# A change to a kernel

A Trainium2 kernel in Tile. Each change is traced through the code before it is run; then its result is given, and at the end why.

## The inputs

From the reference program:

~~~python
D_MODEL = 1024
BATCH = 1
SEQ = 1024
DEPTH = 1
GDN_HEADS = 4
GDN_HEAD_DIM = 128
GDN_WIDTH = GDN_HEADS * GDN_HEAD_DIM
GDN_CONV = 4
GDN_CHUNK = 64
DIL_HEADS = 8
DIL_HEAD_DIM = 64
DIL_WIDTH = DIL_HEADS * DIL_HEAD_DIM
DIL_PATTERNS = ((128, 1), (512, 4), (2048, 16))
BAND_BLOCK = 128
MIX_WIDTH = GDN_WIDTH + DIL_WIDTH
IN_COLS = 3 * GDN_WIDTH + GDN_WIDTH + 2 * GDN_HEADS + 3 * DIL_WIDTH
D_FF = 2816
FFN_CONV = 3
EPS = 1e-6
kernel_name = "hymba_gdn_dilated_convffn"
_drawn_inputs = setup_inputs
def setup_inputs(seed: int = 0) -> dict:
    key = jax.random.key(seed)
    ks = jax.random.split(key, 14)
    f32 = jnp.float32
    x = jax.random.normal(ks[0], (BATCH, SEQ, D_MODEL), f32)
    norm1_w = 1.0 + 0.02 * jax.random.normal(ks[1], (DEPTH, D_MODEL), f32)
    w_in = jax.random.normal(ks[2], (DEPTH, D_MODEL, IN_COLS), f32) * D_MODEL ** -0.5
    conv_qkv_w = jax.random.normal(ks[3], (DEPTH, GDN_CONV, 3 * GDN_WIDTH), f32) * GDN_CONV ** -0.5
    a_log = jnp.log(jax.random.uniform(ks[4], (DEPTH, GDN_HEADS), f32, 1.0, 16.0))
    dt = jnp.exp(jax.random.uniform(ks[5], (DEPTH, GDN_HEADS), f32, math.log(1e-3), math.log(1e-1)))
    dt_bias = dt + jnp.log(-jnp.expm1(-dt))
    gdn_norm_w = 1.0 + 0.02 * jax.random.normal(ks[6], (DEPTH, GDN_HEAD_DIM), f32)
    w_out = jax.random.normal(ks[7], (DEPTH, MIX_WIDTH, D_MODEL), f32) * MIX_WIDTH ** -0.5
    norm2_w = 1.0 + 0.02 * jax.random.normal(ks[8], (DEPTH, D_MODEL), f32)
    w_up = jax.random.normal(ks[9], (DEPTH, D_MODEL, 2 * D_FF), f32) * D_MODEL ** -0.5
    ffn_conv_w = jax.random.normal(ks[10], (DEPTH, FFN_CONV, 2 * D_FF), f32) * FFN_CONV ** -0.5
    w_down = jax.random.normal(ks[11], (DEPTH, D_FF, D_MODEL), f32) * D_FF ** -0.5
    final_norm_w = 1.0 + 0.02 * jax.random.normal(ks[12], (D_MODEL,), f32)
    return {"x": x, "norm1_w": norm1_w, "w_in": w_in, "conv_qkv_w": conv_qkv_w,
            "a_log": a_log, "dt_bias": dt_bias, "gdn_norm_w": gdn_norm_w, "w_out": w_out,
            "norm2_w": norm2_w, "w_up": w_up, "ffn_conv_w": ffn_conv_w, "w_down": w_down,
            "final_norm_w": final_norm_w}
def setup_inputs(seed=0):
    import zlib
    import numpy as np
    out = dict(_drawn_inputs(seed))
    spreads = {}
    factors = {'norm1_w': 3.633, 'gdn_norm_w': 6.476, 'norm2_w': 12.03, 'final_norm_w': 8.342}
    for name, (base, spread) in spreads.items():
        noise = np.random.default_rng([zlib.crc32(name.encode()), seed]).standard_normal(out[name].shape)
        drawn = base * np.exp(spread * noise) if base else spread * noise
        out[name] = __import__('jax').numpy.asarray(drawn.astype(out[name].dtype))
    for name, factor in factors.items():
        out[name] = (out[name] * factor).astype(out[name].dtype)
    return out
~~~

## The kernel

This version passes the check below. Parts that the changes do not touch are left out, as marked.

~~~python
import numpy as np
from contextlib import ExitStack
import concourse.bass as bass
import concourse.tile as tile
from concourse import mybir
F32 = mybir.dt.float32
F32R = mybir.dt.float32r
AF = mybir.ActivationFunctionType
OP = mybir.AluOpType
AX = mybir.AxisListType
PSUM = bass.MemoryType.PSUM
DRAM = bass.MemoryType.DRAM
P = 128
S = 1024
KT = 8
H = 4
NCH = 8
FT = 22
NEG = -1.0e30
APART = 0.5
KSLACK = 1.0
EPS = 1e-6
SLOTS = {"kT": 2, "kU": 2, "dv": 2, "dw": 2, "kt": 4, "uy": 5, "qa": 4, "ev": 2, "go": 2, "Xa": 7, "Xb": 9}
TURNS = {"kT*": ("kT", "kU"), "dv*": ("dv", "dw"), "X": ("Xa",) * 7 + ("Xb",) * 9}
HTAGS = ("kU", "kU", "dw", "dw", "kt", "kt", "kt", "kt", "uy", "uy", "uy", "uy", "uy", "qa", "qa", "qa", "qa",
# ... lines 26 to 28 left out
PTAGS = ("Xb",) * 9 + ("Xa",) * 2
TOKEN = "pe"
SLACK = 3.0
HOP = 0.5
ASLACK = 1.2
MSLACK = 1.5
PSLACK = 0.5
TSLACK = -1.0, -1.1
SSLACK = -1.0
URGENT = 400
VISITS = ((("a0",),), (("a1", "b0"),), (("a2", "b1"), ("c0",)), (("a3", "b2"), ("c1", "d0")),
          (("b3",), ("c2", "d1")), (("c3", "d2"),), (("d3",),))
VISITS = [[[(s[0], int(s[1])) for s in run] for run in visit] for visit in VISITS]
DENSE = ([("k", 3), ("V", 0), ("V", 1)] + [(c, h) for h in range(4) for c in "qv"]
         + [("a", p, i) for p in range(4) for i in range(2)] + [("z", h) for h in range(4)])
class Weave:
    def __init__(self):
        self.pe = 0.0
        self.free = {}
        self.ready = {}
        self.made = {}
        self.used = {}
        self.rings = {}
        self.streams = []
        self.done = set()
    def add(self, level, gen):
        self.streams.append([self.pe, level, len(self.streams), gen])
    def slot(self, tile, tag, bufs):
        ring = self.rings.setdefault(tag, [])
        name = tile.tensor.name
        self.ready[name] = self.used.get(ring[-bufs], 0.0) if len(ring) >= bufs else 0.0
        ring.append(name)
        return tile
    def slot_free(self, tag, bufs):
        ring = self.rings.get(tag, [])
        return self.used.get(ring[-bufs], 0.0) - self.pe if len(ring) >= bufs else 0.0
    def account(self, engine, us, outs, ins, lag):
        names = [a.tensor.name for a in outs + ins]
        free = max(self.free.get(engine, 0.0), self.pe)
        t = max([free] + [d.get(n, 0.0) for n in names for d in (self.ready, self.made)]) + us
        self.free[engine] = free + us
        for n in names:
            self.used[n] = max(self.used.get(n, 0.0), t + lag)
        for a in outs:
            self.ready[a.tensor.name] = t + lag
    def product(self, us, out, *ins):
        names = [a.tensor.name for a in ins] + [out.tensor.name]
        self.pe = max([self.pe] + [self.ready.get(n, 0.0) for n in names]) + us
        for n in names:
            self.used[n] = max(self.used.get(n, 0.0), self.pe + 0.25)
        self.made[out.tensor.name] = self.pe + 0.25
    def need(self, *tiles, slack=0.0):
        return max([0.0] + [self.ready.get(t.tensor.name, 0.0) for t in tiles]) - self.pe + slack
    def until(self, name):
        while name not in self.done:
            yield 0.3
# ... lines 85 to 102 left out
    def __init__(self, wv, eng, name, fixed, per, lag=0.28, first=None):
        self.args = wv, eng, name, fixed, per, lag, first
    def __getattr__(self, op):
        wv, eng, name, fixed, per, lag, first = self.args
        def call(*a, **kw):
            aps = [x for x in a + tuple(kw.values()) if hasattr(x, "tensor")]
            acc = [kw["accum_out"]] if "accum_out" in kw else []
            n = float(np.prod(aps[0].shape[1:]))
            us = 0.3 + 0.165 * n if kw.get("op") == OP.pow else fixed + per * n
            if "func" not in kw and acc and name == "scalar" and a[2] == AF.Square:
                us += 0.15
            wv.account(name, us, aps[:1] + acc, aps[1:], lag)
            if first is None:
                return getattr(eng, op)(*a, **kw)
            with first(offset=URGENT):
                return getattr(eng, op)(*a, **kw)
        return call
def hybrid_layer(tc, I, out):
    nc = tc.nc
    wv = Weave()
    ve = Engine(wv, nc.vector, "vector", 0.07, 0.00105)
    ac = Engine(wv, nc.scalar, "scalar", 0.12, 0.00085)
    uv = Engine(wv, nc.vector, "vector", 0.07, 0.00105, first=tc.high_priority)
    ua = Engine(wv, nc.scalar, "scalar", 0.12, 0.00085, first=tc.high_priority)
    po_ = Engine(wv, nc.gpsimd, "gpsimd", 0.15, 0.0021)
    sy = Engine(wv, nc.sync, "sync", 0.05, 0.00142, 2.2)
    sa = Engine(wv, nc.scalar, "actq", 0.05, 0.00142, 2.2)
    es = ExitStack()
    cp = es.enter_context(tc.tile_pool(name="cp", bufs=1))
    wp = es.enter_context(tc.tile_pool(name="wp", bufs=1))
    lp = es.enter_context(tc.tile_pool(name="lp", bufs=1))
    sp = es.enter_context(tc.tile_pool(name="sp", bufs=1))
    pp_ = es.enter_context(tc.tile_pool(name="pp", bufs=2, space=PSUM))
    dp = es.enter_context(tc.tile_pool(name="dp", bufs=1, space=DRAM))
    def tile_(pool, shape, dt, name, tag, bufs):
        return wv.slot(pool.tile(list(shape), dt, name=name, tag=tag, bufs=bufs), tag, bufs)
    turns = {}
    def A(name, tag, dt=F32, shape=(P, 1024)):
        if tag in TURNS:
            i = turns[tag] = turns.get(tag, -1) + 1
            tag = TURNS[tag][i % len(TURNS[tag])]
        return tile_(lp, shape, dt, name, tag, SLOTS[tag])
    def X(name, dt=F32R):
        return A(name, "X", dt)
    def const(name, shape, src=None):
        t = cp.tile(list(shape), F32, name=name)
        if src is not None:
            sy.dma_start(t, src)
        return t
    order = mybir.DependencyInfo(mybir.DependencyClass.NoSync, mybir.DependencyReason.DATA)
    def after(inst, anchor, reason="keeps a slot free until it is needed"):
        tc.add_manual_dep(inst.ins, anchor.ins.name, order, reason=reason)
    def mm(dst, lhs, rhs, us, start=True, stop=True, **kw):
        tc.stamp_issue_order_token(nc.tensor.matmul(dst, lhs, rhs, start=start, stop=stop, **kw).ins, TOKEN)
        wv.product(us, dst, lhs, rhs)
    def tp(dst, src, idt=None, us=0.11):
        tc.stamp_issue_order_token(nc.tensor.transpose(dst, src, ident if idt is None else idt).ins, TOKEN)
        wv.product(us, dst, src)
    def mm3(dst, lhs, rhs, first, last, **kw):
        us = 0.2135 * rhs[0].shape[-1] / 512
        mm(dst, lhs[0], rhs[0], us, first, False, **kw)
        mm(dst, lhs[0], rhs[1], us, False, False, **kw)
        mm(dst, lhs[1], rhs[0], us, False, last, **kw)
    last = {}
    def split(src, hi, lo):
        last["whi"] = ac.activation(hi, src, AF.Copy)
        return ve.tensor_tensor(lo, src, hi.bitcast(F32), op=OP.subtract)
    def raw_weight(src, n=1024):
        st = tile_(wp, [P, n], F32, "wst", "wst", 2)
        sy.dma_start(st, src)
        return st
    def weight(src, n=1024, st=None, spare=False):
        if st is None:
            st = raw_weight(src, n)
        hi = tile_(wp, [P, n], F32R, "whi", "whi", 2)
        lo = tile_(wp, [P, n], F32R, "wlo", "wlo", 2)
        if spare:
            ac.activation(hi, st, AF.Copy)
            po_.tensor_tensor(lo, st, hi.bitcast(F32), op=OP.subtract)
        else:
            split(st, hi, lo)
        return hi, lo
    def wk_by_halves(src):
        st = raw_weight(src)
        hi = tile_(wp, [P, 1024], F32R, "whi", "whi", 2)
        lo = tile_(wp, [P, 1024], F32R, "wlo", "wlo", 2)
        for h in range(2):
            sl = half(h)
            ua.activation(hi[:, sl], st[:, sl], AF.Copy)
            uv.tensor_tensor(lo[:, sl], st[:, sl], hi[:, sl].bitcast(F32), op=OP.subtract)
        return [t.rearrange("p (k m) -> p k m", k=KT) for t in (hi, lo)]
    def wk(src, st=None):
        return [t.rearrange("p (k m) -> p k m", k=KT) for t in weight(src, st=st)]
    n1 = const("n1", [P, KT])
    sa.dma_start(n1, I["n1"])
    mhalf = const("mhalf", [P, NCH])
    ve.memset(mhalf, -0.5)
    phalf = const("phalf", [P, NCH])
    ve.memset(phalf, 0.5)
    def rsqrt(dst, src, n):
        po_.tensor_tensor(dst, src, mhalf[:, :n], op=OP.pow)
    mixer = dp.tile([8, P, S], F32, name="mixer")
    mdram = dp.tile([H, 32, 1024], F32, name="mdram")
    gdram = dp.tile([NCH * H, P], F32, name="gdram")
    xdram = dp.tile([H, 32, 1024], F32, name="xdram")
    xtdram = dp.tile([H, 32, 1024], F32, name="xtdram")
    apark = dp.tile([4, 2, P, S], F32, name="apark")
    vpark = dp.tile([S, 512], F32, name="vpark")
    qpark = dp.tile([H, P, S], F32, name="qpark")
    atpark = dp.tile([H, P, S], F32, name="atpark")
    xpark = dp.tile([KT, P, S], F32, name="xpark")
    upark = dp.tile([FT, P, S], F32, name="upark")
    def bank(tag, name="ps"):
        return tile_(pp_, (P, 512), F32, name, tag, 2)
    def next_bank(tag, *tiles, slack=0.0):
        while max(wv.need(*tiles), wv.slot_free(tag, 2)) + slack > 1e-3:
            yield max(wv.need(*tiles), wv.slot_free(tag, 2)) + slack
        return bank(tag)
    def half(i):
        return slice(i * 512, i * 512 + 512)
    def v8(t):
        return t.rearrange("p (c t) -> p c t", c=NCH)
    warm = tile_(sp, [P, P], F32, "warm", "r1", 1)
    ve.memset(warm, 1.0)
    xs, xts = [], []
    acc = A("acc", "go")
    wk0 = []
    def split_x(xt, k, sl):
        hi, lo = xs[k]
        if k == 0:
            mid = sl.start + 256
            ve.tensor_scalar(hi[:, mid:sl.stop], xt[:, mid:sl.stop], n1[:, k:k + 1], None, op0=OP.mult)
            inst = ua.activation(hi[:, sl.start:mid], xt[:, sl.start:mid], AF.Copy, scale=n1[:, k:k + 1])
        else:
            inst = ua.activation(hi[:, sl], xt[:, sl], AF.Copy, scale=n1[:, k:k + 1])
        if k == 0:
            after(inst, his[0] if sl.start else whis[0], "in the order of arrival")
        if k == 1:
            after(inst, whis[1], "the weights come first")
        his[k:] = [inst]
        lo_of[0] = uv.scalar_tensor_tensor(lo[:, sl], xt[:, sl], n1[:, k:k + 1], hi[:, sl].bitcast(F32), op0=OP.mult,
                                           op1=OP.subtract)
    def split_first(src, hi, lo):
        whis.append(ua.activation(hi, src, AF.Copy))
        if len(whis) == 3:
            after(whis[2], his[1], "in the order of arrival")
        return uv.tensor_tensor(lo, src, hi.bitcast(F32), op=OP.subtract)
    his, los, lo_of, sqs, whis = [], [], [None], [], []
    def square(k, hi, lo):
        sq = A("sq", "qa")
        late = "the products wait for the splits first"
        after(ac.activation(sq, xts[k], AF.Square), hi, late)
        sqs.append(sq)
        if k == 1:
            after(ve.tensor_tensor(acc, sqs[0], sq, op=OP.add), lo, late)
        elif k > 1:
            after(ve.tensor_tensor(acc, acc, sq, op=OP.add), lo, late)
    for k in range(KT):
        xt = A("xt", ("kT*", "dv*")[k % 2])
        xts.append(xt)
        if k % 2 == 0:
            wst = tile_(wp, [P, 2, 384], F32, "wst", "wst", 2) if k < 4 else A("wst", "ev", shape=(P, 2, 384))
# ... lines 265 to 304 left out
    ve.tensor_scalar(gw2, gnw, 0.5, None, op0=OP.mult)
# ... lines 306 to 337 left out
    rstdB = const("rstdB", [P, S])
# ... lines 339 to 358 left out
    beta = sp.tile([P, NCH, H], F32, name="beta")
    gc = sp.tile([P, NCH, H], F32, name="gc")
    ngam = sp.tile([P, NCH, H], F32, name="ngam")
    ngc = sp.tile([P, NCH, H], F32, name="ngc")
    def gates():
# ... lines 364 to 372 left out
        pt = yield from next_bank("atr", barow)
# ... lines 374 to 378 left out
        ba = sp.tile([P, NCH, 8], F32, name="ba")
# ... lines 380 to 382 left out
        ve.tensor_scalar(beta, beta, 1.0, None, op0=OP.add)
        ve.reciprocal(beta, beta)
        zt = sp.tile([P, NCH, H], F32, name="zt")
        ve.tensor_tensor(zt, ba[:, :, H:], dtb[:, None, :].to_broadcast([P, NCH, H]), op=OP.add)
        az = sp.tile([P, NCH, H], F32, name="az")
        ac.activation(az, zt, AF.Abs)
        ac.activation(az, az, AF.Exp, scale=-1.0)
        ac.activation(az, az, AF.Ln, bias=1.0)
        ve.scalar_tensor_tensor(az, zt, 0.0, az, op0=OP.max, op1=OP.add)
        ea = sp.tile([P, H], F32, name="ea")
        ac.activation(ea, alog, AF.Exp)
        g = sp.tile([P, NCH, H], F32, name="g")
        ve.scalar_tensor_tensor(g, az, -1.0, ea[:, None, :].to_broadcast([P, NCH, H]), op0=OP.mult,
                                       op1=OP.mult)
        pt = yield from next_bank("atr", g)
# ... lines 398 to 407 left out
        wv.done.add("gates")
    def scaled(pair, name, by_class=False, tag="ev", t=None, hs=(0, 1)):
        if t is None:
            t = A(name, tag)
        for h in hs:
            sl = half(h)
            if by_class:
                ve.tensor_tensor(t[:, sl].rearrange("p (n c u) -> p n u c", n=4, c=4),
                                        pair[h].rearrange("p (n u c) -> p n u c", n=4, c=4),
                                        rstdB[:, sl].rearrange("p (n u c) -> p n u c", n=4, c=4), op=OP.mult)
            else:
                ve.tensor_tensor(t[:, sl], pair[h], rstdB[:, sl], op=OP.mult)
        return t
# ... lines 421 to 424 left out
        ac.activation(y, xr, AF.Copy, scale=gcw[:, j, 3:4])
# ... lines 426 to 434 left out
        klast.append(ve.scalar_tensor_tensor(y, xr, 1.0, y, op0=OP.add, op1=OP.mult))
        kends[j - 4] = th, klast[-1]
        return y
    def silu2(xr, name):
        y = A(name, "ev")
        ac.activation(y, xr, AF.Tanh, scale=0.5)
        ve.scalar_tensor_tensor(y, y, 1.0, xr, op0=OP.add, op1=OP.mult)
        return y
    def small(name, bufs=2):
        return tile_(sp, (P, NCH), F32, name, name, bufs)
    G = [dict() for _ in range(H)]
    T = {}
    gated = {}
    def first_keys():
        xr = [scaled(pst[2 * h:2 * h + 2], "xr", tag=("ev", "ev", "qa")[h]) for h in range(3)]
        for h in range(3):
            T["k", h] = conv_silu(xr[h], 4 + h, "kT", "kT*")
            wv.add(3, kprep(h))
            yield wv.need(T["k", h])
# ... lines 454 to 457 left out
        srcs, tiles = [], 0
# ... lines 459 to 468 left out
        def take():
            w = nxt.pop()
            i = place[0] = place[0] + 1
            if i < len(srcs):
                nxt.append(weight(None, st=raw.pop(), spare=i >= 17))
            if i + 1 < len(srcs):
                raw.append(raw_weight(srcs[i + 1]))
            return w
# ... lines 477 to 530 left out
    def tokens(src, dst, scale=None, ss=None):
        for hh in range(2):
            pt = yield from next_bank("atr", src)
            for c in range(4):
                i = 4 * hh + c
                tp(pt[:, c * P:(c + 1) * P], src[:, i * P:(i + 1) * P])
            if dst is not None and scale is None:
                ua.activation(dst[:, half(hh)], pt, AF.Copy)
            for c in range(4):
                i = 4 * hh + c
                if scale is not None:
                    ua.activation(dst[:, i * P:(i + 1) * P], pt[:, c * P:(c + 1) * P], AF.Copy,
                                         scale=scale[:, i:i + 1])
                if ss is not None:
                    sq = tile_(sp, [P, P], F32, "sq", ("osq", "w2", "w3", "r2", "r3", "w1", "r1", "w0")[i], 1)
                    ua.activation(sq, pt[:, c * P:(c + 1) * P], AF.Square, accum_out=ss[:, i:i + 1])
        return dst
    def kprep(h):
        d = G[h]
        kT = T["k", h]
        yield from wv.until("gates")
        yield wv.need(gc)
        dec = A("dec", ("dv", "dw")[h % 2])
        gend = small("gend")
        gel = small("gel")
        rows = gdram.rearrange("(c h) t -> h c t", h=H)[h]
        sy.dma_start(v8(dec), bass.AP(tensor=rows.tensor, offset=rows.offset, ap=[[0, P]] + list(rows.ap)))
        po_.affine_select(v8(dec), v8(dec), pattern=[[0, NCH], [1, P]], compare_op=OP.is_ge, fill=NEG,
                                base=0, channel_multiplier=-1)
        late = "the rows may come later than the keys"
        after(ve.tensor_copy(gel, v8(dec)[:, :, P - 1]), kends[h][1], late)
        def decays():
            for c in range(NCH):
                inst = ac.activation(v8(dec)[:, c, :], v8(dec)[:, c, :], AF.Exp, bias=ngc[:, c, h:h + 1])
                after(inst, kends[h][0], late)
                if h:
                    after(inst, last["whi"], "products wait for the weights first")
        if h == 0:
            decays()
        ve.tensor_tensor(gend, gel, gc[:, :, h], op=OP.subtract)
        eg = small("eg")
        ac.activation(eg, gend, AF.Exp)
        ge = small("ge", 4)
        ac.activation(ge, gel, AF.Exp)
        yield wv.need(kT, slack=SLACK + 1.5 * (h == 0))
        ssk = small("ssk")
        d["ktok"] = yield from tokens(kT, A("ktok", "kt"), None, ssk)
        if h:
            decays()
        ve.tensor_scalar(ssk, ssk, 4.0 * EPS, None, op0=OP.add)
        nk = small("nk", 4)
        po_.tensor_tensor(nk, ssk, phalf, op=OP.pow)
        bp = small("bp", 4)
        ve.reciprocal(bp, ssk)
        ve.tensor_tensor(bp, bp, beta[:, :, h], op=OP.mult)
        ke = small("ke", 4)
        ve.tensor_tensor(ke, bp, eg, op=OP.mult)
        um = A("um", "uy", shape=(P, NCH, P))
        for c0 in range(0, NCH, 4):
            pt = yield from next_bank("atr", slack=KSLACK * (c0 == h == 0))
            for c in range(4):
                cs = slice((c0 + c) * P, (c0 + c + 1) * P)
                mm(pt[:, c * P:(c + 1) * P], kT[:, cs], kT[:, cs], 0.215)
            for c in range(4):
                i = c0 + c
                ve.scalar_tensor_tensor(um[:, i, :], pt[:, c * P:(c + 1) * P], bp[:, i:i + 1],
                                               dec[:, i * P:(i + 1) * P], op0=OP.mult, op1=OP.mult)
        md = mdram[h].rearrange("(c r) (j i) -> r j c i", r=4, j=32)
        for r in range(4):
            b = slice(32 * r, 32 * r + 32)
            sy.dma_start(md[r], um[b, :, b])
        d.update(kT=kT, dec=dec, ge=ge, nk=nk, bp=bp, ke=ke, um=um)
        wv.done.add(("k", h))
        if all(("k", i) in wv.done for i in range(H)):
            forward_sub()
# ... lines 606 to 614 left out
        at = A("at", "qa", shape=(P, NCH, P))
# ... lines 616 to 628 left out
        d.update(rq=rq, gq=gq)
        wv.done.add(("q", h))
    def vprep(h, vT):
        yield from wv.until(("q", h))
        yield wv.need(vT, slack=SLACK)
        G[h]["vtok"] = yield from tokens(vT, A("vtok", ("dv", "dw")[h % 2]), G[h]["nk"])
        wv.done.add(("v", h))
# ... lines 636 to 643 left out
        po_.affine_select(xi, xi, pattern=[[1, 32], [-1, 32]], compare_op=OP.not_equal, fill=1.0, base=0,
                                channel_multiplier=0)
# ... lines 646 to 661 left out
        for pair in range(2):
# ... lines 663 to 676 left out
        w1, w2 = {}, {}
        def v3(b, n):
            return b[:, :NCH * n].rearrange("p (c j) -> p c j", c=NCH)
        def step_a(h, c, o):
            for a, b in halves:
                mm(o[b, c, :], yts[h][a, c, b], x64[h][a, c, 0:32], 0.016)
        def step_b(h, c, o):
            for a, b in halves:
                mm(o[a, c, :], w1[h][b, c, :], yts[h][b, c, b], 0.016)
            b = halves[0][1]
            mm(o[b, c, :], yts[h][b, c, b], w1[h][b, c, :], 0.016)
        def step_c(h, c, o):
            mm(o[up, c, :], yts[h][lo, c, up], x64[h][lo, c, :], 0.076)
        def step_d(h, c, o):
            mm(o[lo, c, :], w2[h][up, c, :], yts[h][up, c, up], 0.076)
        def move_a(h, o):
            w = w1[h] = tile_(sp, [P, NCH, 32], F32, "w1", "t2", 2)
            ac.activation(w[halves[0][1]], o[halves[0][1]], AF.Copy)
            ve.tensor_copy(w[halves[1][1]], o[halves[1][1]])
        def move_b(h, o):
            for a, b in halves:
                ac.activation(yts[h][a, :, b], o[a], AF.Copy, scale=-1.0)
            ve.tensor_scalar(x64[h][32:64, :, 0:32], o[32:64], -1.0, None, op0=OP.mult)
        def move_c(h, o):
            w = w2[h] = tile_(sp, [P, NCH, 64], F32, "w2", "t2", 2)
            ac.activation(w[up], o[up], AF.Copy)
        def move_d(h, o):
            ve.tensor_scalar(yts[h][lo, :, up], o[lo], -1.0, None, op0=OP.mult)
            G[h]["yt"] = yts[h]
            wv.done.add(("m", h))
# ... lines 707 to 723 left out
    def chain_load(h, s):
        t = A("qat", "go" if s == 1 and h < 2 else "qa", shape=(P, 2, 512))
        sy.dma_start(t[:, 0, :], qpark[h][:, half(s)])
        sy.dma_start(t[:, 1, :], atpark[h][:, half(s)])
        return t
    ct = []
    def chain(h):
# ... lines 731 to 734 left out
        kT, ktok, vtok, yt, ge, rq, gq, ke = [d[n] for n in ("kT", "ktok", "vtok", "yt", "ge", "rq", "gq", "ke")]
# ... lines 736 to 740 left out
        ms = small("ms", 4)
        tg = str(h)
        st = None
        for c in range(NCH):
# ... lines 745 to 756 left out
            else:
                yield wv.need(ps, st, slack=HOP)
                mm(ps[:, 0:P], kT[:, cs], st, 0.215)
                r = tile_(sp, [P, P], F32, "r", "r" + tg, 1)
                uv.scalar_tensor_tensor(r, ps[:, 0:P], ngam[:, c, h:h + 1], vtok[:, cs], op0=OP.mult, op1=OP.add)
                yield wv.need(r, slack=HOP)
            mm(ps[:, P:2 * P], yt[:, c, :], r, 0.215)
            w = tile_(sp, [P, P], F32, "w", "w" + tg, 1)
            if c < NCH - 1:
                wke = tile_(sp, [P, P], F32, "wke", "r" + tg, 1)
                uv.tensor_scalar(wke, ps[:, P:2 * P], ke[:, c:c + 1], None, op0=OP.mult)
            ua.activation(w, ps[:, P:2 * P], AF.Copy)
            if c < NCH - 1:
                yield wv.need(wke, slack=HOP)
                mm(ps[:, 2 * P:3 * P], ktok[:, cs], wke, 0.215)
                sn = sts[:, c % 2, :]
                if c == 0:
                    uv.tensor_copy(sn, ps[:, 2 * P:3 * P])
                else:
                    uv.scalar_tensor_tensor(sn, st, ge[:, c:c + 1], ps[:, 2 * P:3 * P], op0=OP.mult, op1=OP.add)
            yield wv.need(w, qa, slack=HOP)
            po = yield from next_bank("atr")
            if c:
                mm(po[:, P:2 * P], qT, st, 0.215)
            mm(po[:, :P], at, w, 0.215)
            ua.activation(vtok[:, cs], po[:, :P], AF.Copy, scale=rq[:, c:c + 1])
            if c:
                uv.scalar_tensor_tensor(vtok[:, cs], po[:, P:2 * P], gq[:, c:c + 1], vtok[:, cs], op0=OP.mult,
                                        op1=OP.add)
            if c < NCH - 1:
                st = sn
            if c % 4 == 3:
                osq = tile_(sp, [P, 4, P], F32, "osq", "t2", 2)
                hs = half(c // 4)
                ac.activation(osq.rearrange("p c d -> p (c d)"), vtok[:, hs], AF.Square)
                ve.tensor_reduce(out=ms[:, c - 3:c + 1], in_=osq, op=OP.add, axis=AX.X)
            wv.done.add(("c", h, c))
        ve.tensor_scalar(ms, ms, 1.0 / 128, EPS, op0=OP.mult, op1=OP.add)
        rsqrt(ms, ms, NCH)
        po_.tensor_tensor(v8(vtok), v8(vtok), ms[:, :, None].to_broadcast([P, NCH, P]), op=OP.mult)
        wv.add(1, finish(h, vtok))
    def finish(h, osb):
        for hh in range(2):
            pt = yield from next_bank("atr", osb)
            for c in range(4):
                i = 4 * hh + c
                tp(pt[:, c * P:(c + 1) * P], osb[:, i * P:(i + 1) * P])
            ot = tile_(sp, [P, 512], F32, "ot", "t2", 2)
            ac.activation(ot, pt, AF.Copy, scale=gw2)
            sy.dma_start(mixer[h][:, half(hh)], ot)
        wv.done.add(("o", h))
    def by_block(t):
        return t.rearrange("p (n c u) -> p n c u", n=NCH, c=4)
    def att_load(pi):
        qT, kT = [A(nm, "uy") for nm in ("qT", "kT")]
        for i, t in enumerate((qT, kT)):
            sy.dma_start(t, apark[pi, i])
        vn, vc = A("vn", "kt"), A("vc", "kt")
        cols = slice(pi * P, (pi + 1) * P)
        by_class = vpark.rearrange("(n u c) d -> c u n d", n=NCH, c=4)
        for c in range(4):
            sy.dma_start(v8(vn)[32 * c:32 * c + 32], by_class[c][:, :, cols])
        rows = vpark.rearrange("(b p c) d -> b p c d", b=2, c=4)
        for b in range(2):
            sy.dma_start(vc.rearrange("p (b c d) -> p b c d", b=2, c=4)[:, b], rows[b][:, :, cols])
        return qT, kT, vn, vc
    HALVES = (slice(0, 64), slice(64, 128))
    def attention():
        for h in range(2):
            yield from wv.until(("c", h, NCH - 1))
        mk = A("mk", "go", shape=(P, 448))
        sy.dma_start(mk, I["mk"])
        for h in range(H):
            yield from wv.until(("o", h))
        for g in range(2):
            yield from wv.until(("V", g))
        yield from wv.until(("a", 0, 1))
        cur = att_load(0)
        def scores(pair, slack):
            for it, tag in zip(pair, ("asc", "atr")):
                n = it["n"]
                it["k0"] = max(n - 1, 0) * P
                it["near"] = (n + 1) * P - it["k0"]
                it["far"] = max(n - 1, 0) * 32
                it["wd"] = it["far"] + it["near"]
                it["ps"] = [bank(tag) for _ in range(2)]
            yield wv.need(*pair[0]["ps"], slack=slack)
            yield wv.need(pair[0]["q"], pair[0]["k"])
            for it in pair:
                n, k0, far, wd = it["n"], it["k0"], it["far"], it["wd"]
                for e, er in enumerate(HALVES):
                    mm(it["ps"][e][:, far:wd], it["q"][er, n * P:(n + 1) * P], it["k"][er, k0:k0 + wd - far],
                       0.00085 * (wd - far))
            for it in pair:
                n, far = it["n"], it["far"]
                for c in range(4 if far else 0):
                    o = slice(32 * c, 32 * c + 32)
                    for e, er in enumerate(HALVES):
                        mm(it["ps"][e][o, :far].rearrange("p (n u) -> p n u", u=32),
                           it["q"][er, n * P + 32 * c:n * P + 32 * c + 32], by_block(it["k"])[er, :far // 32, c, :],
                           0.00022 * far, tile_position=(64 * e, 32 * c))
                softmax(it)
        def softmax(it):
            pss, wd = it.pop("ps"), it["wd"]
            sm = it["sm"] = A("sm", "dv*", shape=(P, 2, 512))
            mx = tile_(sp, [P, 4], F32, "mx", "mx", 4)
            mn, den = mx[:, :2], mx[:, 2:]
            for e in range(2):
                uv.tensor_tensor_reduce(out=sm[:, e, :wd], in0=pss[e][:, :wd], in1=mk[:, 448 - wd:], scale=-0.125,
                                        scalar=-NEG, op0=OP.add, op1=OP.min, accum_out=mn[:, e:e + 1])
            for e in range(2):
                ua.activation(sm[:, e, :wd], sm[:, e, :wd], AF.Exp, bias=mn[:, e:e + 1], scale=-1.0,
                              accum_out=den[:, e:e + 1])
            it["den"] = den
        def ready_to_turn(pair):
            return max(wv.need(it["sm"], slack=t) for it, t in zip(pair, TSLACK))
        def turn(pair):
            pts = A("pt", "dv*", shape=(P, 2, 2, 256))
            for b, (it, tag) in enumerate(zip(pair, ("asc", "atr"))):
                sm, near, far, u, den = it["sm"], it["near"], it["far"], it["u"], it["den"]
                nn, nf = near // P, -(-far // P)
                pt = it["pt"] = pts[:, b]
                pps = [bank(tag) for _ in range(2)]
                pvs = [pp.rearrange("p (e i t) -> p e i t", e=2, t=64) for pp in pps]
                for e in range(2):
                    for i in range(nn + nf):
                        o = far + i * P if i < nn else (i - nn) * P
                        for pv, rr in zip(pvs, HALVES):
                            tp(pv[:, e, i, :], sm[rr, e, o:o + P], ident[rr, rr], 0.055)
                copies = uv.tensor_copy, lambda dst, src: ua.activation(dst, src, AF.Copy)
                for pv, rr, copy in zip(pvs, HALVES, copies):
                    copy(pt.rearrange("p e (i t) -> p e i t", t=P)[:, :, :nn, rr], pv[:, :, :nn, :])
                    for i in range(nf):
                        rows = min(it["far"] - i * P, P)
                        copy(it["pb"][i][:rows, :, u, rr], pv[:rows, :, nn + i, :])
                rd = it["rd"] = tile_(sp, [P, P], F32, "rd", ("r0", "r1", "w0", "w1")[u], 1)
                uv.reciprocal(den, den)
                po_.tensor_copy(rd.rearrange("p (e d) -> p e d", e=2), den[:, :, None].to_broadcast([P, 2, 64]))
        def spread(pair):
            g = pair[0]["g"]
            yield wv.need(g["rb"], *[it["rd"] for it in pair])
            for it in pair:
                tp(g["rb"][:, it["u"] * P:(it["u"] + 1) * P], it["rd"])
            if pair[1]["u"] == 3:
                g["rT"] = tile_(sp, [P, 512], F32, "rT", "t2", 2)
                ac.activation(g["rT"], g["rb"], AF.Copy)
        def values(pair):
            po = pair[0]["g"]["po"]
            yield wv.need(po, pair[0]["pt"], slack=-PSLACK)
            for it in pair:
                u = it["u"]
                for i in range(it["near"] // P):
                    for e, er in enumerate(HALVES):
                        mm(po[er, u * P:(u + 1) * P], v8(it["vn"])[:, it["k0"] // P + i, er],
                           it["pt"][:, e, i * P:(i + 1) * P], 0.11, u == 0 and i == 0, False, skip_group_check=True)
        def merge_classes(g):
            vcv = g["vc"].rearrange("p (b c d) -> p b c d", b=2, c=4)
            po, hh = g["po"], g["hh"]
            yield wv.need(*g["pb"], slack=-PSLACK)
            parts = (((0, 128, 0), (1, 64, 2)) if hh else ((0, 64, 2),))
            for b, rows, u in parts:
                for c in range(4):
                    for e, er in enumerate(HALVES):
                        mm(po[er].rearrange("p (u t) -> p u t", u=4)[:, u:, 32 * c:32 * c + 32],
                           vcv[:rows, b, c, er], g["pb"][b][:rows, e, u:, 32 * c:32 * c + 32], 0.11 - 0.028 * u,
                           False, c == 3 and b == hh, skip_group_check=True)
        def give(g):
            po, hh = g["po"], g["hh"]
            oT = tile_(sp, [P, 512], F32, "oT", "t2", 2)
            by = [t.rearrange("p (n c u) -> p n c u", n=4, c=4) for t in (po, g["rT"])]
            ve.tensor_tensor(oT.rearrange("p (n u c) -> p n c u", n=4, c=4), *by, op=OP.mult)
            if g["pi"] < 3 or hh == 0:
                sy.dma_start(mixer[4 + g["pi"]][:, half(hh)], oT)
            else:
                last["oT"] = oT
            if hh == 1:
                wv.done.add(("o", 4 + g["pi"]))
        pipe = [None, None]
        def advance(pair):
            older, newer = pipe
            if newer is not None:
                yield ready_to_turn(newer)
            if older is not None:
                g = older[0]["g"]
                if older[0]["u"] == 0:
                    g.update(po=bank("ch"), rb=bank("ch"))
                yield from spread(older)
            if newer is not None:
                turn(newer)
            if older is not None:
                yield from values(older)
                if older[1]["u"] == 3:
                    yield from merge_classes(g)
                    give(g)
            if pair is not None:
                yield from scores(pair, 0.3 if older is None else SSLACK)
            pipe[:] = newer, pair
        for pi in range(4):
            q, k, vn, vc = cur
            for hh in range(2):
                if hh == 1 and pi < 3:
                    yield from wv.until(("a", pi + 1, 1))
                    cur = att_load(pi + 1)
                pb = [A("pb", "qa", shape=(P, 2, 4, P)) for _ in range(1 + hh)]
                if pi == 3 and hh == 1:
                    wv.done.add("last group")
                for rows, b in (((slice(96, 128), 0), (slice(32, 64), 1)) if hh else ((slice(32, 64), 0),)):
                    po_.memset(pb[b][rows, :, 0 if b < hh else 2, :], 0.0)
                g = dict(pb=pb, hh=hh, pi=pi, vc=vc)
                for u in (0, 2):
                    yield from advance([dict(n=4 * hh + i, u=i, q=q, k=k, vn=vn, pb=pb, g=g)
                                        for i in (u, u + 1)])
        for _ in range(2):
            yield from advance(None)
        wv.done.add("attention")
    ots = {}
    x1 = {}
    MORDER = (0, 4, 1, 5, 2, 6, 3, 7)
    def load_residual(m):
        x1[m] = A("x1", "kT")
        sy.dma_start(x1[m], I["xT"][m * P:(m + 1) * P, :])
# ... lines 978 to 1041 left out
    B = {n: [None] * 4 for n in ("B11", "B21", "B22", "T1", "T2", "T3", "T4")}
    hcount = [0]
    def block(name, tag):
        t = A(name, tag, F32R, (P, 2, 512))
        return t[:, 0, :], t[:, 1, :]
    def hblock(name, i):
        b = B[name][i] = block(name, HTAGS[hcount[0]])
        hcount[0] += 1
        return b
    def split_block(b, src):
        return [ac.activation(b[0], src, AF.Copy),
                ve.tensor_tensor(b[1], src, b[0].bitcast(F32), op=OP.subtract)]
# ... lines 1054 to 1080 left out
    def rms2_power():
        ps = bank("atr")
        for c in range(NCH):
            mm(ps[:, c:c + 1], rstdB[:, c * P:(c + 1) * P], ones[:, :1], 0.215)
        rs = sp.tile([P, NCH], F32, name="rs")
        uv.tensor_scalar(rs, ps[:, :NCH], 1.0 / 1024, EPS, op0=OP.mult, op1=OP.add)
        rsqrt(rs, rs, NCH)
        return rs
    def rms2_spread(rs):
        for h in range(2):
            pb = bank("atr")
            for c in range(4):
                tp(pb[:, c * P:(c + 1) * P], rs[:, 4 * h + c:4 * h + c + 1].to_broadcast([P, P]))
            ve.tensor_copy(rstdB[:, half(h)], pb)
    W = {}
    raws = {}
    def load_up(n):
        raws[n] = []
        for gu in range(2):
            t = tile_(wp, [P, 1024], F32, "wst", "wst" if gu == 0 or n == 0 else "whi", 2)
            sy.dma_start(t, I["wu"][n, gu])
            raws[n].append(t)
    def up_weights(n, names):
# ... lines 1104 to 1106 left out
        made = []
        def combine(dst, a, b, op):
            made.append(ve.tensor_tensor(dst, a, b, op=op))
        if "A11" in names:
# ... lines 1111 to 1137 left out
    def up_first():
        load_up(0)
        up_weights(0, ("A11", "S1"))
    PRODUCTS = {"P1": ("A11", "B11"), "P2": ("A12", "B21"), "P3": ("S4", "B22"), "P4": ("A22", "T4"),
                "P5": ("S1", "T1"), "P6": ("S2", "T2"), "P7": ("S3", "T3")}
    def up_product(n, name, pt, first=True, last=True, ks=range(4)):
        wn, hn = PRODUCTS[name]
        w = W[n][wn]
        for k in ks:
            yield wv.need(pt, w[0], w[1], *B[hn][k][:2])
            mm3(pt, [t[:, k * P:(k + 1) * P] for t in w[:2]], B[hn][k][:2], first and k == 0, last and k == 3,
                skip_group_check=True)
# ... lines 1150 to 1182 left out
        def rest():
            yield from up_product(n, "P3", pc, False)
            ve.tensor_tensor(xg[:, half(1)], u2, pc, op=OP.add)
            del W[n]
            up_tail(n, xg, xu)
        ve.tensor_tensor(xu, xu, rstdB, op=OP.mult)
# ... lines 1189 to 1203 left out
        ve.tensor_tensor(yg, yg, yu, op=OP.mult)
        sy.dma_start(upark[n], yg)
    UORDER = ("A11", "S1", "S2", "S3", "A12", "S4", "A22")
# ... lines 1207 to 1221 left out
    HT = FT // 2
# ... lines 1223 to 1226 left out
    LAST = 5
    wcount = [0]
    def wd_tile(name="wd"):
        wcount[0] += 1
        return tile_(wp, [P, 2, 512], F32, name, ("wst", "whi", "wlo")[wcount[0] % 3], 2)
    def raw_tile(src):
        t = wd_tile()
        sy.dma_start(t, src)
        return t
    def wd_rows(j, mg):
        v = I["wd"].rearrange("(e j p) c -> j p e c", e=2, p=P)
        return v[j, :, :, mg * 512:mg * 512 + 512]
    def acts(name, tag, j, hh):
        t = A(name, tag, shape=(P, 2, 512))
        sy.dma_start(t, upark.rearrange("(e j) p t -> j p e t", e=2)[j, :, :, half(hh)])
        return t
    def split_pair(src):
        hi, lo = [], []
        for d in (hi, lo):
            d.append(A("pr", PTAGS[pcount[0] % len(PTAGS)], F32R, (P, 2, 512)))
            pcount[0] += 1
        made = split_block((hi[0], lo[0]), src)
        highs.append(made[0])
        lows.append(made[1])
        return [(hi[0][:, i, :], lo[0][:, i, :]) for i in range(2)]
    def split_one(src, tag=None):
        if tag is None:
            tag = PTAGS[pcount[0] % len(PTAGS)]
            pcount[0] += 1
        t = A("pr", tag, F32R, (P, 2, 512))
        b = t[:, 0, :], t[:, 1, :]
        lows.append(split_block(b, src)[1])
        return b
    highs, lows, added = [], [], []
    def behind(inst, n):
        after(inst, added[n], "the banks of the stage are added first")
    def prep(stage, j):
# ... lines 1264 to 1290 left out
        elif stage == 2:
# ... lines 1292 to 1300 left out
            ve.tensor_tensor(r[:, 0, :], r[:, 1, :], r[:, 0, :], op=OP.subtract)
            ops[stage, j] = list(zip(split_pair(g), split_pair(r)))
            if j == 1:
                behind(lows[-1], 15)
# ... lines 1305 to 1308 left out
    def load_x1(mg, hh):
        for m in range(4 * mg, 4 * mg + 4):
            if not hh:
                x1h[m] = A("x1h", ("kT", "kT", "dv", "dv", "Xa", "Xa", "Xa", "Xa")[m])
            sy.dma_start(x1h[m][:, half(hh)], xpark[m][:, half(hh)])
    def down(pd, i, op, sl, first, last_):
        (whi, wlo), (hhi, hlo) = op
        c = slice(i * P, (i + 1) * P)
        mm3(pd[:, sl], (whi[:, c], wlo[:, c]), (hhi[:, sl], hlo[:, sl]), first, last_, skip_group_check=True)
    def part(m, hh, sl):
        return slice(512 * hh + sl.start, 512 * hh + sl.stop)
    def add_to(pd, m, hh, sl):
        x = x1h[m][:, part(m, hh, sl)]
        added.append(ve.tensor_tensor(x, x, pd[:, sl], op=OP.add))
        return added[-1]
    def complete(m, hh, sl, apart=False):
        sp_ = part(m, hh, sl)
        x = x1h[m][:, sp_]
        sq = tile_(sp, [P, 512], F32, "sq3", "t2", 2)
        if apart:
            ve.tensor_tensor(sq[:, sl], x, x, op=OP.mult)
            return sq
        ac.activation(sq[:, sl] if m else rstdB[:, sp_], x, AF.Square)
        if m:
            ve.tensor_tensor(rstdB[:, sp_], rstdB[:, sp_], sq[:, sl], op=OP.add)
    def mean_of(hh, sl, tag, more=None):
        n_ = (sl.stop - sl.start) // P
        ss = bank(tag)
        for src, o in ((rstdB, 512 * hh + sl.start), (more, sl.start)):
            if src is not None:
                for c in range(n_):
                    mm(ss[:, c:c + 1], src[:, o + c * P:o + c * P + P], ones[:, :1], 0.215,
                       src is rstdB and (c == 0 or more is None), src is more or more is None, skip_group_check=True)
        rs = tile_(sp, [P, 4], F32, "rs3", "rs3", 2)
        uv.tensor_scalar(rs[:, :n_], ss[:, :n_], 1.0 / 1024, EPS, op0=OP.mult, op1=OP.add)
        rsqrt(rs[:, :n_], rs[:, :n_], n_)
        return rs
    def turned(rs, sl, tag):
        pb = bank(tag)
        for c in range((sl.stop - sl.start) // P):
            tp(pb[:, c * P:(c + 1) * P], rs[:, c:c + 1].to_broadcast([P, P]))
        return pb
    def scale_out(hh, sl, pb, ms=range(8), queues=(sy,), anchor=None):
        for m in ms:
            x = x1h[m][:, part(m, hh, sl)]
            inst = ve.scalar_tensor_tensor(x, x, fw[:, m:m + 1], pb[:, :sl.stop - sl.start], op0=OP.mult, op1=OP.mult)
            if anchor is not None:
                after(inst, anchor, "the sums of the last banks go first")
            queues[m % len(queues)].dma_start(out[m * P:(m + 1) * P, part(m, hh, sl)], x)
    def final_norm(hh, sl, tags, between=None):
        rs = mean_of(hh, sl, tags[0])
        if between is not None:
            between()
        scale_out(hh, sl, turned(rs, sl, tags[1]))
    STEPS = [(s_, j) for s_ in range(4) for j in range(HT)]
    XLOADS = {6: (0, 0), 12: (1, 0), 14: (0, 1), 16: (1, 1)}
    ADDS = (((0, 0), (0, 0)), ((0, 1), (1, 1)), ((1, 1), (0, 1)))
# ... lines 1366 to 1369 left out
        pb = [bank(t, "dw") for t in ("hf", "ch") for _ in range(2)]
# ... lines 1371 to 1394 left out
        def last_product(i, sl):
            for j in range(HT - LAST, HT):
                down(pa[i], i, ops[3, j][0], sl, False, j == HT - 1)
            total = add_to(pa[i], 4 + i, 0, sl)
            return total, complete(4 + i, 0, sl, sl.start > 0 and i == 3)
# ... lines 1400 to 1430 left out
    def tile_of(c):
        return w[:, c:c + 128].reshape(8, 128, 128).transpose(1, 0, 2).reshape(128, 1024)
    wi = np.stack([tile_of(c) for c in cols])
    w0 = np.concatenate([w[:, c:c + 128] for c in (512, 640, 768)], axis=1)
    w0 = w0.reshape(4, 2, 128, 384).transpose(0, 2, 1, 3)
# ... lines 1436 to 1465 left out
def kernel(**inputs):
    import concourse.bacc as bacc
    from concourse.bass_utils import run_bass_kernel_spmd
    arrays = host_inputs(inputs)
    nc = bacc.Bacc("TRN2", target_bir_lowering=False, num_devices=1)
    I = {n: nc.dram_tensor(f"in_{n}", a.shape, mybir.dt.from_np(a.dtype), kind="ExternalInput").ap()
         for n, a in arrays.items()}
    out = nc.dram_tensor("out_xT", (1024, S), F32, kind="ExternalOutput").ap()
    with tile.TileContext(nc, schedule_with_timeline_sim=True) as tc:
        hybrid_layer(tc, I, out)
    r = run_bass_kernel_spmd(nc, [{f"in_{n}": a for n, a in arrays.items()}], core_ids=[0])
    return np.ascontiguousarray(r.results[0]["out_xT"].T).reshape(1, S, 1024)
~~~

## The check

Each version is built for the chip and then run in the instruction-level simulator with its race detector on. The run must end, and the outputs must be finite and agree with the reference within bounds. A version can fail by a data race, a semaphore race, a deadlock, NaN or inf, wrong values, a read of memory that it has not written, or a refusal by the build. The simulator fills memory that was never written with NaN and refuses most reads of bytes that still belong to an earlier tile. Tile gives a tile its slot at its first write; tiles of one tag take their slots in the order in which the code first writes them, while other ready work may be reordered; a deadlock over slots is found when the kernel is built.

## Change 1, to the kernel above

~~~diff
--- before.py
+++ after.py
@@ -541,9 +541,11 @@
                 if scale is not None:
                     ua.activation(dst[:, i * P:(i + 1) * P], pt[:, c * P:(c + 1) * P], AF.Copy,
                                          scale=scale[:, i:i + 1])
-                if ss is not None:
-                    sq = tile_(sp, [P, P], F32, "sq", ("osq", "w2", "w3", "r2", "r3", "w1", "r1", "w0")[i], 1)
-                    ua.activation(sq, pt[:, c * P:(c + 1) * P], AF.Square, accum_out=ss[:, i:i + 1])
+            if ss is not None:
+                sq = tile_(sp, [P, 4, P], F32, "sq", "t2", 2)
+                (ua if dst is None else ac).activation(sq.rearrange("p c d -> p (c d)"),
+                                                       pt if dst is None else dst[:, half(hh)], AF.Square)
+                ve.tensor_reduce(out=ss[:, 4 * hh:4 * hh + 4], in_=sq, op=OP.add, axis=AX.X)
         return dst
     def kprep(h):
         d = G[h]
~~~

### Trace

1. The diff has one hunk, in `tokens`. The four per-chunk squares into `sq` `[P, P]` (eight single-buffer tags, `accum_out` into `ss[:, i:i+1]`) are removed. After the chunk loop, one `sq` `[P, 4, P]` is taken from pool `sp`, tag `"t2"`, 2 bufs. One Square of 512 columns fills it, read from `pt` when `dst is None` and otherwise from `dst[:, half(hh)]`. A VectorE `tensor_reduce` then writes `ss[:, 4*hh:4*hh+4]`.

2. Do the indices still name the same sums? For hh=0, `pt` columns 0..511 are chunks 0..3, and `sq[:, c, :]` is `pt[:, c*128:(c+1)*128]`. The reduce along X gives `[P, 4]` into `ss` columns 0..3. For hh=1 it fills columns 4..7. `ssk` is `small`, `[P, 8]`, so all eight columns are written before `ve.tensor_scalar(ssk, ssk, 4.0 * EPS, ...)`. The grouping is closed by these ranges.

3. Is `dst` the unscaled value when squared? The kprep call is `tokens(kT, A("ktok", "kt"), None, ssk)`: scale is None, so `ua.activation(dst[:, half(hh)], pt, AF.Copy)` writes exactly the 512 columns squared next. Only a call with both scale and `ss` would square scaled data; vprep passes no `ss`. The qprep call is left out, but its values agree with the old ones whenever scale is None.

4. Who orders `ua` Copy, `ac` Square and `ve` reduce? `ua` and `ac` are both `nc.scalar`, differing only in priority. The Square reads the bytes of `dst` that the Copy writes, and the reduce reads `sq`; these are tracked tile accesses, for which Tile makes the semaphores. High priority cannot cross a data dependency. Under `dst is None` the Square reads `pt`, whose four transposes precede it. No unordered pair results.

5. Operands: ScalarE reads fp32 PSUM, 512 columns, one 2 KiB bank, and writes SBUF. VectorE reduces SBUF fp32 along the free dimension, which the Trainium skill's VectorE page allows. The wrapper handles `tensor_reduce(out=..., in_=...)` through `kw.values()`: out comes first, so `aps[:1]` is `ss`. `sq.rearrange("p c d -> p (c d)")` merges contiguous dimensions. Legal.

6. Space: `sq` is 4*128*4 = 2048 bytes. Tag `"t2"` already holds `osq` `[P, 4, P]`, `ot` `[P, 512]` and `w2` `[P, NCH, 64]`, each 2048 bytes. The ring does not grow, and the `"osq"` tag loses this user.

7. Can the two-slot `"t2"` ring lock? In kprep alone: sq(0), sq(1), then sq of the next head waits for the first reduce. That reduce needs only its own Square and `ss`; nothing later in PE order. It drains.

8. Against `merges`: `w1` lives from `move_a` to `step_b`, `w2` from `move_c` to `step_d`. By VISITS, after visit 3 (`a2 b1`, `c0`) `w1[2]` and `w2[0]` fill both slots until visit 4. Can a qprep `sq` fall in that gap? kprep cannot: `forward_sub()` runs only when all `("k", i)` are done. qprep can be interleaved, since it is a separate stream.

9. Such an `sq` waits for `step_b(2)`, a later PE instruction. If it squares `pt`, its `"atr"` bank is held. The second half takes the other `"atr"` bank; a third `"atr"` request in PE order ahead of visit 4 would then close a cycle: PE waits for the bank, the bank for Square, Square for `w1[2]`, and that for PE. The Weave does not foresee it, because `slot` knows only uses already emitted. So a deadlock needs a tokens half and enough further `"atr"` allocations inside one short gap.

10. How wide is the gap? A visit's matmuls and moves are short (0.016 to 0.076 per product, then a few small copies). The bank request after a tokens half also waits in the model for the Square, whose estimate is 0.12 + 512*0.00085 + 0.28, about 0.84. Getting through both halves and a third bank in one gap is possible but tight. The placement of qprep and the banks of merges are left out (qprep, merges, run), so no cycle follows from the printed lines.

11. One `sq` inserted between visits only shifts the ring: `w1[3]` then takes the slot of `sq` or that of `w2[0]`, the latter freed by `step_d(0)` in the same visit, whose inputs do not include `w1[3]`. The later `osq` and `ot` are short-lived.

12. Weighed: values, operands, space and ordering close. The riskiest new access is the Square from `pt` into a `"t2"` slot held by `w1`/`w2`; what releases it is `step_b`/`step_d` in the next visit, provided no third `"atr"` bank comes first. The forecast is a pass, with a slot deadlock as the chief remaining risk.

Verdict before the run: it passes the check (chance of passing: 70 in 100).

### Result

The version deadlocked.

~~~text
DeadlockException: Deadlock detected!
Tile vn_3121 (needed by I-3123, InstDMACopy from kernel.py::116) is waiting for a slot of tag 'kt' of pool 'lp' (bufs=4); all of that tag's slots are held by ktok_639, ktok_734, ktok_766, ktok_818.
Tile qat_2463 (needed by I-2464, InstDMACopy from kernel.py::116) is waiting for a slot of tag 'go' of pool 'lp' (bufs=2); all of that tag's slots are held by x64_1522, x64_1536.
Tile wst_2221 (needed by I-2222, InstDMACopy from kernel.py::116) is waiting for a slot of tag 'wst' (without tag= or offset=, a tile's tag is its name) of pool 'wp' (bufs=2); all of that tag's slots are held by wst_1901, wst_2146.
Tile sq_1875 (needed by I-1876, InstActivation from kernel.py::118) is waiting for a slot of tag 't2' of pool 'sp' (bufs=2); all of that tag's slots are held by w1_1852, w2_1867.
Tile whi_2142 (needed by I-2144, InstActivation from kernel.py::116) is waiting for a slot of tag 'whi' (without tag= or offset=, a tile's tag is its name) of pool 'wp' (bufs=2); all of that tag's slots are held by whi_1684, whi_1897.
Tile ps_1910 (needed by I-1911, InstMatmult from kernel.py::156) is waiting for a slot of tag 'atr' of pool 'pp' (bufs=2); all of that tag's slots are held by ps_1870, ps_1878.
If the tiles on a line above must be live at the same time, raise bufs= for their tag or give some of them another tag.
  line 1476, in kernel: with tile.TileContext(nc, schedule_with_timeline_sim=True) as tc:
~~~

## Trying a fix

Step 9 found it: sq_1875 waits for 't2', held by w1_1852 and w2_1867, while ps_1910 waits for 'atr', held by ps_1870 and ps_1878. The squares must release their bank without a slot freed by later products. Squaring inside the bank needs no slot or space.

~~~diff
--- before.py
+++ after.py
@@ -543,8 +543,7 @@
                                          scale=scale[:, i:i + 1])
             if ss is not None:
-                sq = tile_(sp, [P, 4, P], F32, "sq", "t2", 2)
-                (ua if dst is None else ac).activation(sq.rearrange("p c d -> p (c d)"),
-                                                       pt if dst is None else dst[:, half(hh)], AF.Square)
-                ve.tensor_reduce(out=ss[:, 4 * hh:4 * hh + 4], in_=sq, op=OP.add, axis=AX.X)
+                (ua if dst is None else ac).activation(pt, pt if dst is None else dst[:, half(hh)], AF.Square)
+                ve.tensor_reduce(out=ss[:, 4 * hh:4 * hh + 4], in_=pt.rearrange("p (c d) -> p c d", c=4), op=OP.add,
+                                 axis=AX.X)
         return dst
     def kprep(h):
~~~

The bank now waits only for its transposes, the copy, the Square, the reduce and the slot of `ss`, which the old squares needed too. No 't2' slot enters, so the cycle opens without extra SBUF. The fp32 PSUM write and reduction are legal, and tracked accesses order copy, Square and reduce. The bank is held longer, and the changed estimates may shift the interleaving of streams and expose another slot cycle; that is the smaller risk. Chance of passing: 84 in 100.

The patched version passed the check.

The run confirms that squaring in the bank removes the cycle; not run on a chip, the patched version cures the fault for the check. "The bank now waits only for" leaves something out: in `kprep` the Copy is also the first write of `ktok`, so the bank waits for a `kt` slot too. The call that passes no `dst` and the placement of the request for `ps_1910` are in left-out lines, so that no other slot cycle opens rests on the run and not on printed code. What it gives up against change 1: with `dst` given, the bank was free there after the Copy and is now held through Square and reduce. A tag of its own for `sq` is another place, at a cost in SBUF.

## Why change 1 failed

The rule, from the check's text: a tile takes its slot at its first write, and a tag's slots go in code order. Where TensorE's issue order is fixed, as `tc.stamp_issue_order_token` in `mm` and `tp` fixes it here, a tile that gates the release of a PSUM bank must therefore not wait for a slot that is freed only by a TensorE product issued after one that needs that bank. Before the change, the squares of `tokens` used eight single-buffer tags outside the ring of `move_a` and `move_c`, so no square waited for a slot of `w1` or `w2`.

On a chip. The build stops while the instructions are being ordered, so no program exists and nothing reaches a chip.

The trace in hindsight. Steps 8 and 9 found the cycle. Step 10 then set it aside as "possible but tight", on a model time of about 0.84. `next_bank` yields on `slot_free` and `need`, which are estimates: `self.used.get(ring[-bufs], 0.0)` counts only the uses emitted so far, as step 9 itself had noted of `slot`. An estimate adds no dependency. Step 10 is also wrong that the bank request after a `tokens` half waits in the model for its Square: `slot_free` looks at `ring[-bufs]` with two bufs, so the next request looks at the bank before that half's, and only the one after it looks at the half's own bank.

Step 12's "provided no third `"atr"` bank comes first" therefore rested on nothing that enforces the proviso. Step 7's "It drains" holds for kprep alone. The message does not give the heads of the two tiles that hold `t2`, so step 8's exact pair, `w1[2]` with `w2[0]`, is not confirmed. Step 11's harmless shift was argued for one `sq`, without the banks. The patched version takes the squares out of the ring, so none of these arguments is needed.

To carry over. When a change moves a temporary into a small shared ring, list the ring's other tenants whose release needs a later TensorE product; if the new tile's reader or writer also holds a PSUM bank that TensorE wants earlier, treat it as a deadlock unless a line, not a time estimate, excludes the order.
